# A change to a kernel

A Trainium2 kernel in Tile. Each change is traced through the code before it is run; then its result is given, and at the end why.

## The inputs

From the reference program:

~~~python
D_MODEL = 1024
BATCH = 1
SEQ = 2048
DEPTH = 1
N_META = 16
GRID_W = 64
HEAD_DIM = 128
N_Q_HEADS = 4
N_KV_HEADS = 2
Q_GROUP = N_Q_HEADS // N_KV_HEADS
ATTN_W = N_Q_HEADS * HEAD_DIM
KV_W = N_KV_HEADS * HEAD_DIM
N_FOURIER_GROUPS = 4
FOURIER_GROUP_W = 128
FOURIER_W = N_FOURIER_GROUPS * FOURIER_GROUP_W
MIX_W = ATTN_W + FOURIER_W
IN_PROJ_W = ATTN_W + 2 * KV_W + FOURIER_W
D_FF = 4 * D_MODEL
Q_BLOCK = 128
ROPE_THETA = 10000.0
ROPE_AXIS_DIM = HEAD_DIM // 2
RMS_EPS = 1e-6
kernel_name = 'hymba_axial_gqa_fnet_encoder_block'
_drawn_inputs = setup_inputs
def setup_inputs(seed: int = 0) -> dict:
    key = jax.random.key(seed)
    ks = jax.random.split(key, 16)
    f32 = jnp.float32
    def gain(k, shape):
        return 1.0 + 0.02 * jax.random.normal(k, shape, f32)
    x = jax.random.normal(ks[0], (BATCH, SEQ, D_MODEL), f32)
    meta_tokens = jax.random.normal(ks[1], (N_META, D_MODEL), f32)
    g_mix = gain(ks[2], (DEPTH, D_MODEL))
    w_in = jax.random.normal(ks[3], (DEPTH, D_MODEL, IN_PROJ_W), f32) * D_MODEL ** -0.5
    g_q = gain(ks[4], (DEPTH, HEAD_DIM))
    g_k = gain(ks[5], (DEPTH, HEAD_DIM))
    w_fourier = jax.random.normal(ks[6], (DEPTH, N_FOURIER_GROUPS, FOURIER_GROUP_W, FOURIER_GROUP_W), f32) * FOURIER_GROUP_W ** -0.5
    g_attn_out = gain(ks[7], (DEPTH, ATTN_W))
    g_fourier_out = gain(ks[8], (DEPTH, FOURIER_W))
    w_out = jax.random.normal(ks[9], (DEPTH, MIX_W, D_MODEL), f32) * MIX_W ** -0.5
    g_mlp = gain(ks[10], (DEPTH, D_MODEL))
    w_up = jax.random.normal(ks[11], (DEPTH, D_MODEL, D_FF), f32) * D_MODEL ** -0.5
    w_down = jax.random.normal(ks[12], (DEPTH, D_FF, D_MODEL), f32) * D_FF ** -0.5
    g_final = gain(ks[13], (D_MODEL,))
    return {'x': x, 'meta_tokens': meta_tokens, 'g_mix': g_mix, 'w_in': w_in, 'g_q': g_q, 'g_k': g_k,
            'w_fourier': w_fourier, 'g_attn_out': g_attn_out, 'g_fourier_out': g_fourier_out, 'w_out': w_out,
            'g_mlp': g_mlp, 'w_up': w_up, 'w_down': w_down, 'g_final': g_final}
def setup_inputs(seed=0):
    import zlib
    import numpy as np
    out = dict(_drawn_inputs(seed))
    spreads = {}
    factors = {'g_q': 5.227,
     'g_k': 4.577,
     'g_attn_out': 5.432,
     'g_fourier_out': 5.578,
     'g_mlp': 3.862,
     'g_final': 2.742}
    for name, (base, spread) in spreads.items():
        noise = np.random.default_rng([zlib.crc32(name.encode()), seed]).standard_normal(out[name].shape)
        drawn = base * np.exp(spread * noise) if base else spread * noise
        out[name] = __import__('jax').numpy.asarray(drawn.astype(out[name].dtype))
    for name, factor in factors.items():
        out[name] = (out[name] * factor).astype(out[name].dtype)
    return out
~~~

## The kernel

This version passes the check below. Parts that the changes do not touch are left out, as marked.

~~~python
import itertools
import math
from contextlib import ExitStack, nullcontext
import numpy as np
import concourse.bass as bass
import concourse.tile as tile
from concourse import mybir
from concourse._compat import with_exitstack
F32 = mybir.dt.float32
R32 = mybir.dt.float32r
AF = mybir.ActivationFunctionType
ALU = mybir.AluOpType
AX = mybir.AxisListType
PSUM = bass.MemoryType.PSUM
DRAM = bass.MemoryType.DRAM
P = 128
D = 1024
SEQ = 2048
META = 16
L = SEQ + META
# ... lines 21 to 24 left out
NG = 4
FF = 4096
KT = D // P
NT = SEQ // P
HALF = L // 2
QUART = HALF // 2
REM = 96
MR = 96
CH = QUART // 2
CHP = 272
EPS = 1e-6
BLOCKS = [(0, 2), (2, 2), (4, 2), (6, 2)]
NATIVE = 2
LAG = 2
WAKE = 6
UNIT = 18 + LAG
# ... lines 41 to 48 stand in the diff
A_BUFS = 11
ISQ = 1.0 / math.sqrt(HD)
def f32v(ap):
    return ap.bitcast(F32)
class Split:
    def __init__(self, nc):
        self.nc = nc
    def __call__(self, hi, lo, src, scale=None):
        nc = self.nc
        if scale is None:
            self.high = nc.scalar.copy(hi, src)
            self.low = nc.vector.tensor_tensor(lo, src, f32v(hi), op=ALU.subtract)
        else:
            nc.scalar.activation(hi, src, AF.Copy, scale=scale)
            self.low = nc.vector.scalar_tensor_tensor(lo, src, scale, f32v(hi), op0=ALU.mult, op1=ALU.subtract)
def mm3(nc, out, a, b, first, last, chain=False):
    nc.tensor.matmul(out, a[0], b[0], start=first, stop=False, skip_group_check=chain)
    nc.tensor.matmul(out, a[0], b[1], start=False, stop=False, skip_group_check=chain)
    nc.tensor.matmul(out, a[1], b[0], start=False, stop=last, skip_group_check=chain)
def ins_of(x):
    return getattr(x, "ins", x)
def bc(ap, shape):
    return ap.broadcast_to(shape)
# ... lines 72 to 74 left out
class Lines:
    def __init__(self, pool, small):
        self.pool, self.small = pool, small
    def release(self):
        self.pool.release()
    def tile(self, shape, dt, **kw):
        size = 4 * math.prod(shape[1:])
        if size <= SMALL:
            return self.small.tile(list(shape), dt, **kw)
        if size % LINE == 0:
            return self.pool.tile(list(shape), dt, **kw)
        n = -(-size // LINE) * LINE // 4
        t = self.pool.tile([shape[0], n], dt, **kw)[:, :math.prod(shape[1:])]
        return t if len(shape) == 2 else t.rearrange("p (a b) -> p a b", a=shape[1])
class Small:
    def __init__(self, pool):
        self.pool, self.slots = pool, {}
    def tile(self, shape, dt, tag, bufs=1, **kw):
        size = max(self.slots.get(tag, (0, 0))[1], -(-4 * math.prod(shape[1:]) // 32) * 32)
        self.slots[tag] = (bufs, size)
        return self.pool.tile(shape, dt, tag=tag, bufs=bufs, **kw)
# ... lines 96 to 100 left out
def encoder_block(ctx: ExitStack, tc: tile.TileContext, x, meta, w_in, w_f,
                  w_out, w_up, w_down, g_fin, g_cols, g_rows, c_id, c_rope, c_dft, c_even, c_odd, c_rem, out):
    nc = tc.nc
    split = Split(nc)
# ... lines 105 to 107 left out
    small = Small(ctx.enter_context(tc.tile_pool(name="small", bufs=1)))
    const = Lines(ctx.enter_context(tc.tile_pool(name="const", bufs=1)), small)
    dram = ctx.enter_context(tc.tile_pool(name="dram", bufs=1, space=DRAM))
    mmp = ctx.enter_context(tc.tile_pool(name="mmp", bufs=4, space=PSUM))
    def bank(name, shape=(P, 512)):
        return mmp.tile(list(shape), F32, name=name, tag="mm")
    ey = Lines(ctx.enter_context(tc.tile_pool(name="ey", bufs=1)), small)
# ... lines 115 to 125 stand in the diff
        rows = META if j == "m" else P
        for a in range(1 if j == "m" else 2):
            t = tp.tile([P, D], F32, name=f"x_{j}_{a}", tag="x", bufs=3)
            src = meta if j == "m" else x[(2 * j + a) * P:(2 * j + a + 1) * P, :]
            nc.sync.dma_start(t[:rows], src)
            xs[j, a] = t
    load_x(0)
    cols = small.tile([P, 24], F32, name="cols", tag="cols")
    nc.sync.dma_start(cols, g_cols)
    ident = const.tile([P, P], F32, name="ident")
    nc.sync.dma_start(ident, c_id)
# ... lines 137 to 144 left out
    def rstd_of(pool, ss, n, width, tag, rows=P):
        ms = pool.tile([P, n], F32, name="ms_" + tag, tag="ms_" + tag, bufs=2 if pool is tp else 4)
        nc.vector.tensor_scalar(ms[:rows], ss, 1.0 / width, EPS, op0=ALU.mult, op1=ALU.add)
        rs = pool.tile([P, n], F32, name="rs_" + tag, tag="rs_" + tag, bufs=2 if pool is tp else 4)
        nc.gpsimd.tensor_tensor(rs[:rows], ms[:rows], mhalf[:rows, :n], op=ALU.pow)
        return rs
    q_d = [dram.tile([P, 2, NQ, 256], F32, name=f"q_d{b}") for b in range(8)]
    k_d = dram.tile([P, NKV, 2, SEQ + MR], F32, name="k_d")
    v_d = dram.tile([P, NKV, 2, NT, P], F32, name="v_d")
# ... lines 154 to 159 stand in the diff
    def t2k(name, shape, dt=R32):
        return tp.tile(list(shape), dt, name=name, tag="t2k", bufs=17)
    def wake():
        t = t2k("wake", [P, 512], F32)
        nc.vector.memset(t, 1.0)
        ps = bank("pwake")
        for _ in range(WAKE):
# ... lines 167 to 169 left out
    W = {}
    raws = {}
    def load_w(k, c0):
        raws[k, c0] = t2k(f"wraw{c0}_{k}", [P, 512], F32)
        nc.sync.dma_start(raws[k, c0], w_in[k * P:(k + 1) * P, c0:c0 + 512])
    def split_w(k, c0):
        pool, w = (wu, 512) if c0 == 1024 else (wqk, 1024)
        if (k, w) not in W:
            W[k, w] = [pool.tile([P, w], R32, name=f"w{h}{w}_{k}") for h in "hl"]
        c = slice(c0 % 1024, c0 % 1024 + 512)
        split(W[k, w][0][:, c], W[k, w][1][:, c], raws.pop((k, c0)), c_mix(k))
    hT = {}
    LAST = SEQ // 256 - 1
    early = {}
    def norm_x(j, a):
        rows = META if j == "m" else P
        t = xs[j, a]
        ss = tp.tile([P, 2], F32, name=f"ss_{j}_{a}", tag="ss", bufs=2)
        for h in range(2):
            junk = tbank(f"jk_{j}_{a}_{h}")
            nc.scalar.activation(junk[:rows], t[:rows, h * 512:(h + 1) * 512], AF.Square,
                                 accum_out=ss[:rows, h:h + 1])
# ... lines 192 to 195 left out
    def norm_first():
        ss = tp.tile([P, 2, 2], F32, name="ss_0", tag="ss", bufs=2)
        for h in range(2):
            for a in range(2):
# ... lines 200 to 202 left out
                else:
                    nc.vector.scalar_tensor_tensor(junk, v, 1.0, v, op0=ALU.mult, op1=ALU.mult,
                                                   accum_out=ss[:, a, h:h + 1])
# ... lines 206 to 215 left out
    def prep(j):
# ... lines 217 to 221 left out
        if j == LAST:
            norm_x("m", 0)
            pm = tbank("pt_m", (P, KT, META))
        hT[j] = []
        for kk in range(KT // 2):
            yield
            ps = tbank(f"pt_{j}_{kk}")
            for i in range(2):
                for a in range(2):
# ... lines 231 to 245 stand in the diff
        if j == LAST - 1:
            load_x("m")
    def h_op(j, k, sl):
        if j == "m":
# ... lines 250 to 302 stand in the diff
        got = {}
        todo = [(c, a) for c in chunks for a in range(n_a)]
        if outer:
            for c, a in todo:
                got[c, a] = bank(f"p{c}_{j}_{a}")
            for k in range(KT):
                for c, a in todo:
                    c0 = 0 if c == "q" else 512
                    mm3(nc, got[c, a][:rows], h_op(j, k, slice(a * P, a * P + rows)), w_op(k, c0, c0 + 512),
                        k == 0, k == KT - 1)
            yield got
        else:
            for a in range(n_a):
                for c in chunks:
                    ps = got[c, a] = bank(f"p{c}_{j}_{a}")
                    c0 = 0 if c == "q" else 512
                    for k in range(KT):
                        mm3(nc, ps[:rows], h_op(j, k, slice(a * P, a * P + rows)), w_op(k, c0, c0 + 512),
                            k == 0, k == KT - 1)
                    yield got
    def post(j, a, pq, pkv):
        m = j == "m"
        rows = MR if m else P
        t = NT if m else 2 * j + a
        cs = tp.tile([P, 2, P], F32, name=f"cs_{t}", tag="cs", bufs=1)
        nc.sync.dma_start(cs[:rows], c_rope[t * P:t * P + rows, :, :])
        cg = tp.tile([P, 2, 2, P], F32, name=f"cg_{t}", tag="cg", bufs=1)
        for i in range(2):
            nc.gpsimd.tensor_tensor(cg[:rows, i], cs[:rows], gqk[:rows, i], op=ALU.mult)
        ss = tp.tile([P, 6], F32, name=f"sq_{t}", tag="sqs", bufs=2)
        qn = tp.tile([P, 6, P], F32, name=f"qn_{t}", tag="qn")
# ... lines 334 to 344 stand in the diff
            ps = (pq if i == 0 else pkv)[:rows, :(a1 - a0) * P]
            shape = [rows, a1 - a0, P]
            nc.vector.tensor_tensor(qn[:rows, a0:a1], ps.rearrange("p (h e) -> p h e", e=P),
                                    bc(rs[:rows, a0 - h0:a1 - h0].rearrange("p (h o) -> p h o", o=1), shape),
                                    op=ALU.mult)
            nc.vector.tensor_tensor(t1[:rows, a0:a1], qn[:rows, a0:a1], bc(cg[:rows, i, 0:1, :], shape), op=ALU.mult)
            t2 = tp.tile([P, 4, P], F32, name=f"t2_{t}_{i}", tag="t2", bufs=1)
            v5 = lambda ap: ap.rearrange("p h (a s e) -> p h a s e", a=2, s=2)
            nc.vector.tensor_tensor(v5(t2[:rows, :a1 - a0]), v5(qn[:rows, a0:a1])[:, :, :, ::-1, :],
                                    bc(v5(cg[:rows, i, 1:2, :]), [rows, a1 - a0, 2, 2, 32]), op=ALU.mult)
            nc.vector.tensor_tensor(qn[:rows, a0:a1], t1[:rows, a0:a1], t2[:rows, :a1 - a0], op=ALU.add)
        vt = t2k(f"vt_{t}", [P, 2, 2, P])
        vr = tp.tile([P, 2, P], F32, name=f"vr_{t}", tag="vr", bufs=1)
        nc.scalar.copy(vr[:rows], pkv[:rows, 256:].rearrange("p (g e) -> p g e", g=2))
        if m:
            vs, hi = f32v(vt[:, :, 0, :]), vt[:, :, 1, :]
            nc.vector.memset(vs[:rows], 0.0)
            nc.scalar.copy(hi[:rows], vr[:rows])
            for o in (0, 32):
                nc.vector.tensor_copy(vs[o:o + META], f32v(hi[o:o + META]))
            nc.vector.tensor_tensor(vs[64:64 + META], vr[64:64 + META], f32v(hi[64:64 + META]), op=ALU.subtract)
            nc.sync.dma_start(v_m, vs[:rows])
        else:
            split(vt[:, :, 0, :], vt[:, :, 1, :], vr)
            nc.sync.dma_start(v_n[:, :, t, :], vr)
            nc.sync.dma_start(v_d[:, :, :, t, :].rearrange("p g l e -> p (g l) e"),
                              f32v(vt.rearrange("p g l e -> p (g l) e")))
        for _ in range(4 if j == 0 else 1):
            yield
        if not m:
            ps = tbank(f"ptq_{t}")
            for h in range(4):
                nc.tensor.transpose(ps[:, h * P:(h + 1) * P], qn[:, h, :], ident)
            qt = tp.tile([P, 2, NQ, P], R32, name=f"qt_{t}", tag="qt", bufs=1)
            v = ps.rearrange("p (h n) -> p h n", h=4)
            split(qt[:, 0], qt[:, 1], v)
            nc.sync.dma_start(q_d[t // 2].rearrange("p l h n -> p (l h) n")[:, :, (t % 2) * P:(t % 2 + 1) * P],
                              f32v(qt.rearrange("p l h n -> p (l h) n")))
        yield
        ps = tbank(f"ptk_{t}")
        for g in range(NKV):
            nc.tensor.transpose(ps[:, g * P:g * P + rows], qn[:rows, 4 + g, :], ident[:rows, :rows])
        kt = t2k(f"kt_{t}", [P, NKV, 2, P])
        v = ps[:, :NKV * P].rearrange("p (g n) -> p g n", g=2)[:, :, :rows]
        split(kt[:, :, 0, :rows], kt[:, :, 1, :rows], v)
# ... lines 390 to 392 left out
    def drain(*gens):
        gens = list(gens)
        while gens:
            for g in list(gens):
                try:
                    next(g)
                except StopIteration:
                    gens.remove(g)
    for k in range(4):
        load_w(k, 0)
        load_w(k, 512)
    drain(prep(0))
    for k in range(KT):
        if k >= 4:
            load_w(k, 0)
            load_w(k, 512)
        for c0 in (0, 512):
            with ExitStack() as behind:
                for i in ("hl" if k or c0 else ("x00", "x11")):
                    behind.enter_context(tc.issue_after(early[i]))
# ... lines 413 to 421 stand in the diff
    nc.sync.dma_start(wf, w_f.rearrange("g c d -> c g d"))
    cw = [mid.tile([P, NG, P], F32, name=f"cw{i}") for i in range(2)]
    def chan_dft():
        for i in range(2):
            ps = bank(f"pcw{i}")
            nc.tensor.matmul(ps, cs_t[:, i, :], wf.rearrange("p g d -> p (g d)"), start=True, stop=True)
# ... lines 428 to 448 stand in the diff
        full, rest = ROWS[tr]
        return (EV, UA, EV, UA)[tr], full, rest, len(full) // 2 if tr < 2 else len(full)
    def load_tables(tr):
        src, full, rest, n_tab = sources(tr)
        rem = ft.tile([P, NG, REM], F32, name=f"rem{tr}", tag="rem", bufs=1)
        nc.vector.memset(rem, 0.0)
        for o in (0, 32, 64):
            for lo, hi in rest:
                nc.vector.tensor_copy(rem[:, :, o:o + hi - lo], src[:, :, lo:hi])
                o += hi - lo
        tabs = []
        for nt in list(range(n_tab)) + [len(full)]:
            rows = P if nt < n_tab else REM
            raw = ft.tile([P, TW], F32, name=f"traw{tr}_{nt}", tag="traw", bufs=3)
            nc.sync.dma_start(raw[:rows], (c_even[tr, nt] if tr < 2 else c_odd[tr - 2, nt]) if rows == P else c_rem[tr])
            raw = raw.rearrange("p (c n) -> p c n", c=2)
            hi = ft.tile([P, 2, CHP], R32, name=f"thi{tr}_{nt}", tag="thi", bufs=T_BUFS[1])[:, :, :CH]
            with ExitStack() as behind:
                for i in last_acts:
                    behind.enter_context(tc.issue_after(i))
                nc.scalar.copy(hi[:rows], raw[:rows])
                if rows == P:
                    lo = ft.tile([P, 2, CHP], R32, name=f"tlo{tr}_{nt}", tag="tlo", bufs=T_BUFS[0])[:, :, :CH]
                    nc.vector.tensor_tensor(lo, raw, f32v(hi), op=ALU.subtract)
                    tabs.append((hi, lo))
                else:
                    nc.vector.tensor_tensor(hi[32:64], raw[32:64], f32v(hi[32:64]), op=ALU.subtract)
                    tabs.append(hi)
        tables[tr] = tabs, rem
    def transform(tr):
        src, full, rest, n_tab = sources(tr)
        if tr not in tables:
            load_tables(tr)
        tabs, rem = tables[tr]
        acts = []
        for nt in range(len(full) + 1):
            rows = P if nt < len(full) else REM
            ps = bank(f"pa{tr}_{nt}", (P, NG, P))
            for g in range(NG):
                a = src[:, g, full[nt]:full[nt] + P] if rows == P else rem[:, g, :]
                nc.tensor.matmul(ps[:rows, g, :], a, cw[tr % 2][:, g, :],
                                 start=True, stop=True)
            hi = fp.tile([P, NG, P], R32, name=f"ahi{tr}_{nt}", tag="ahi", bufs=F_BUFS[1])
            cp = nc.scalar.copy(hi[:rows], ps[:rows])
            if rows == P:
# ... lines 494 to 501 stand in the diff
                last_acts[:] = [ins_of(cp), ins_of(sb)]
        def product(g, c):
            ps = bank(f"py{tr}_{g}_{c}", (P, CH))
            for q in range(n_tab):
                hi, lo = acts[q + c * n_tab if tr < 2 else q]
                mm3(nc, ps, (hi[:, g, :], lo[:, g, :]), (tabs[q][0][:, c], tabs[q][1][:, c]), q == 0, False)
# ... lines 508 to 559 stand in the diff
        got = []
        if e0 < m:
            got.append((t0, o0 + e0, e0, min(e1, m) - e0))
        if e1 > m:
            s = max(e0, m)
            got.append((t1, o1 + s - m, s, e1 - s))
        return got
    def fourier():
        for par in range(2):
            pc = transform(2 * par)
            yield
            C = {}
            for g in range(NG):
                for c in range(2):
                    ps = pc(g, c)
                    C[g, c] = fp.pool.tile([P, CHP], F32, name=f"C{par}_{g}_{c}", tag="C", bufs=8)[:, :CH]
                    nc.scalar.copy(C[g, c], ps)
                yield
            sn = transform(2 * par + 1)
            yield
            for g in range(NG):
                for c in range(2):
                    ps = sn(g, c)
                    i0, step = (c * CH, 1) if par else (1 + c, 2)
                    m0 = -(min(i0 - 8, 0) // step)
                    e0, e1 = i0 + step * m0 - 8, i0 + step * (CH - 1) - 8
                    (t, col, _, n), = y_runs(par, e0, e1 + 1)
                    nc.vector.tensor_tensor(t[:, g, col:col + n:step], C[g, c][:, m0:], ps[:, m0:], op=ALU.subtract)
                    m1 = CH - 1 if (par == 0 and c == 1) else CH
                    e1 = SEQ // 2 - par - i0
                    e0 = e1 - step * (m1 - 1)
# ... lines 591 to 601 stand in the diff
    def misc(name, shape=(P, 512)):
        return app.tile(list(shape), F32, name=name, tag="misc")
    KVG = {}
    KC = 4 * P
    KCP = 640
    def load_k(b, g):
        kts = []
        for c in range(4):
            n = KC + (MR if c == 3 else 0)
            kt = ap.tile([P, 2, KCP if c == 3 else KC], R32, name=f"kt_{b}_{g}_{c}", tag=f"KT{c // 3}",
# ... lines 612 to 632 left out
    def attention():
# ... lines 634 to 636 left out
        def start(u):
            b, g = units[u]
            native = u < NATIVE
            q = (ap if u else ap2).tile([P, 2, 2, 256], R32, name=f"q_{u}", tag="q" if u else "acc", bufs=1)
# ... lines 641 to 644 left out
                load_v(b, g, native)
            q = q.rearrange("p l h n -> p l (h n)")
            state[u] = dict(q=(q[:, 0], q[:, 1]), S=[], k=KVG["k"][1], v=KVG["v"][2], native=native)
        def scores(u, i):
            s = state[u]
            nm = f"{u}_{i}"
# ... lines 651 to 660 stand in the diff
                s["S"].append(S)
                nc.scalar.copy(S[:rows], ps[:rows])
                M = s["M"] = s["M"][:, 0]
                nc.vector.tensor_tensor(M[:rows], M[:rows], S[:rows], op=ALU.max)
                return
            if i % 2 == 0:
                s["S"].append(ap.tile([P, 2, 512], F32, name="S_" + nm, tag="S", bufs=S_BUFS))
            S = s["S"][-1]
            nc.scalar.copy(S[:, i % 2], ps)
            if i == 3:
                M = s["M"] = ap.tile([P, 2, 512], F32, name=f"M_{u}", tag="M", bufs=1)
                nc.vector.tensor_tensor(M, s["S"][0], S, op=ALU.max)
            elif i % 2 and i > 3:
                M = s["M"]
# ... lines 675 to 694 left out
        def softmax(u, i):
            s = state[u]
            nm = f"{u}_{i}"
            vt = s["v"]
            if i == NT:
                S = s["S"][-1][:MR]
# ... lines 701 to 712 left out
            S = s["S"][j]
# ... lines 714 to 725 left out
                nc.vector.tensor_tensor(acc, s["S"][0], p, op=ALU.add)
# ... lines 727 to 738 left out
        def finish(u):
# ... lines 740 to 748 left out
            hl = ap.tile([P, 2, 512], R32, name=f"ohl_{u}", tag="M", bufs=1)
# ... lines 750 to 767 left out
        for u in range(len(units)):
# ... lines 769 to 774 left out
                if nx and i >= LAG:
                    scores(u + 1, i - LAG)
                yield
            if nx:
                stats(u + 1)
            if u < TURNS:
# ... lines 781 to 787 stand in the diff
        nc.sync.dma_start(raw, w_out[512 + k * P:512 + (k + 1) * P, h * 512:(h + 1) * 512])
        wt[k, h] = tuple(keep.tile([P, 512], R32, name=f"wf{e}{k}_{h}") for e in "hl")
        split(*wt[k, h], raw, c_fo(k))
    def out_f():
        xts, ops = {}, {}
        def load(t):
            xts[t] = op_.tile([P, D], F32, name=f"xo_{t}", tag="xo", bufs=2)
            nc.sync.dma_start(xts[t], x[t * P:(t + 1) * P, :])
        def rows(t):
            hi = op_.tile([P, NG, P], R32, name=f"yh_{t}", tag="yh", bufs=2)
            lo = op_.tile([P, NG, P], R32, name=f"yl_{t}", tag="yl", bufs=2)
            sq = op_.tile([P, NG, P], F32, name=f"ysq_{t}", tag="ysq", bufs=2)
            for par in range(2):
                for src, col, e, n in y_runs(par, 64 * t, 64 * t + 64):
# ... lines 802 to 838 left out
    class Att:
# ... lines 840 to 843 left out
        def upto(self, steps):
            while self.n < min(steps, self.cap):
                self.n += 1
                if next(self.gen, "end") == "end":
                    self.n = 1 << 30
    att = Att()
    def wtile(src, name, scale=None):
        raw = wp.tile([P, 512], F32, name="wr_" + name, tag="wr", bufs=3)
        nc.sync.dma_start(raw, src)
        hi = wp.tile([P, 512], R32, name="wh_" + name, tag="wh", bufs=4)
        lo = wp.tile([P, 512], R32, name="wl_" + name, tag="wl", bufs=4)
        split(hi, lo, raw, scale)
        return hi, lo
    need = [1 + TURNS + UNIT * 2 * (b0 + n) for b0, n in BLOCKS]
    def mix(gen, n, a0, a1, skip=0):
        i = 0
        for _ in gen:
# ... lines 861 to 866 stand in the diff
        for i, _ in enumerate(gen):
            if i >= n and todo:
                with ExitStack() as behind:
                    for j in last_acts:
                        behind.enter_context(tc.issue_after(j))
# ... lines 872 to 878 stand in the diff
    wp = Lines(tc.alloc_tile_pool(name="wp", bufs=1, reuse_waits="tile"), small)
# ... lines 880 to 887 stand in the diff
    atp = Lines(tc.alloc_tile_pool(name="atp", bufs=1, reuse_waits="tile"), small)
    mp = Lines(tc.alloc_tile_pool(name="mp", bufs=1, reuse_waits="tile"), small)
    H, MT = {}, {}
    def a_tile(name, dt=F32):
        return mp.tile([P, 512], dt, name=name, tag="a", bufs=A_BUFS)
    SC = {}
    def out_a(b, beside=iter(())):
        b0, n = BLOCKS[b]
        T = 2 * n
        H[b] = hs = []
        for t in range(T):
            h = hps[b == 1].tile([P, D], F32, name=f"h_{b}_{t}", tag="h", bufs=4)
            nc.sync.dma_start(h, h_d[2 * b0 + t])
            hs.append(h)
        ps = misc(f"pas_{b}", (P, T))
# ... lines 903 to 905 left out
        ss = mp.tile([P, 4], F32, name=f"ass_{b}", tag="ass", bufs=1)
# ... lines 907 to 909 left out
        A = (atp if b > 1 else ey).tile([P, 2, NQ, 512], R32, name=f"at_{b}", tag="at" if b > 1 else "e0")
# ... lines 911 to 913 left out
        part = []
        for half in range(2):
            c = slice(half * 512, (half + 1) * 512)
            pss = [bank(f"poa_{b}_{half}_{t}") for t in range(T)]
# ... lines 918 to 936 left out
            for t in range(T):
                nc.vector.scalar_tensor_tensor(hs[t][:, c], pss[t], ra[:, t:t + 1], hs[t][:, c],
                                               op0=ALU.mult, op1=ALU.add)
                nc.scalar.activation(a_tile(f"hj_{b}_{t}_{half}"), hs[t][:, c], AF.Square,
                                     accum_out=sums[t][:, half:half + 1])
                if half == 0:
                    part.append(mp.tile([P, 1], F32, name=f"hsm_{b}_{t}", tag="hsm", bufs=4))
# ... lines 944 to 957 left out
    def transposes(b):
        T = 2 * BLOCKS[b][1]
# ... lines 960 to 962 left out
        for kk in range(KT // 2):
            for k in (2 * kk, 2 * kk + 1):
                ps = app.tile([P, 512], F32, name=f"pmt_{b}_{k}", tag="S", bufs=2)
# ... lines 966 to 971 left out
        for kk in range(KT // 2):
# ... lines 973 to 977 left out
                ps = app.tile([P, 512], F32, name=f"pmt_{b}_{k}", tag="S", bufs=2)
# ... lines 979 to 984 left out
    def up(b, grp):
        N = 256 * BLOCKS[b][1]
        f0 = grp * 512
        pss = [bank(f"pup_{b}_{grp}_{f}") for f in range(4)]
# ... lines 989 to 1004 left out
        for f in range(4):
# ... lines 1006 to 1008 left out
            hl = tuple(a_tile(f"a{e}_{b}_{grp}_{f}", R32)[:, :N] for e in "hl")
# ... lines 1010 to 1012 left out
    def down(b, grp, halves=(0, 1)):
        T = 2 * BLOCKS[b][1]
# ... lines 1015 to 1021 left out
        for half in halves:
            c = slice(half * 512, (half + 1) * 512)
            pss = [bank(f"pdn_{b}_{grp}_{half}_{t}") for t in range(T)]
# ... lines 1025 to 1030 left out
            for t in range(T):
                nc.vector.scalar_tensor_tensor(H[b][t][:, c], pss[t], SC[b][:, t:t + 1], H[b][t][:, c],
                                               op0=ALU.mult, op1=ALU.add)
                if last:
                    nc.scalar.activation(a_tile(f"fj_{b}_{t}_{half}"), H[b][t][:, c], AF.Square,
                                         accum_out=sums[t][:, half:half + 1])
    def load_gfin(b, tiles=None, eng=nc.sync):
# ... lines 1038 to 1041 left out
    def final(b, gfin=None):
# ... lines 1043 to 1045 left out
        for t in range(2 * n):
            ss = MT[b, "f"][t]
# ... lines 1048 to 1055 left out
    def head(b):
        if b:
# ... lines 1058 to 1062 left out
            drain(tr)
# ... lines 1064 to 1069 left out
        todo = [b + 1]
        def ahead():
            if todo and att.n >= need[todo[0]] + 2:
                c = todo.pop()
                yield from out_a(c)
                if c == 2:
                    yield from flip_early(c)
        for grp in range(8 if b == 0 else 7):
            yield from up(b, grp)
            yield from ahead()
            if grp < 7 - b:
                yield from down(b, grp)
# ... lines 1082 to 1088 stand in the diff
    mix(head(1), n1, a1, a2)
    drain(down(1, 6))
    drain(out_a(3))
    ap2.release()
    ap.release()
    app.release()
    yp = tc.alloc_tile_pool(name="yp", bufs=4, space=PSUM)
# ... lines 1096 to 1098 left out
    s_d = [dram.tile([P, 7, 4, 512], F32, name=f"s_d{g}") for g in range(4)]
    sp = Lines(tc.alloc_tile_pool(name="sp", bufs=1, side="right", reuse_waits="tile"), small)
    ra = Lines(tc.alloc_tile_pool(name="ra", bufs=1, side="right", reuse_waits="tile"), small)
    rb = Lines(tc.alloc_tile_pool(name="rb", bufs=1, side="right", reuse_waits="tile"), small)
# ... lines 1103 to 1112 left out
                hi, lo = (sp.tile([P, 4, 256], R32, name=f"wu{e}{name}_{g}", tag="wu" + e, bufs=4) for e in "hl")
# ... lines 1114 to 1148 left out
        for hi, lo in zip(*tiles):
# ... lines 1150 to 1171 left out
    for _ in up(1, 7):
        next(fl, None)
    drain(fl)
# ... lines 1175 to 1178 left out
    drain(down(1, 7, (0,)))
# ... lines 1180 to 1182 left out
    drain(down(1, 7, (1,)))
    b_form("6", in_wp("6"), b22t)
    mp.release()
    sl = Lines(tc.alloc_tile_pool(name="sl", bufs=1, reuse_waits="tile"), small)
# ... lines 1187 to 1192 left out
    sl4 = Lines(tc.alloc_tile_pool(name="sl4", bufs=1, reuse_waits="tile"), small)
    b_form("4", in_pool(sl4, "4"), b21)
    ra.release()
    pc = Lines(tc.alloc_tile_pool(name="pc", bufs=1, side="right", reuse_waits="tile"), small)
# ... lines 1197 to 1224 left out
    for g in range(8):
        X, Y, p1, u2, p5, C = ({} for _ in range(6))
        def keep(name, p, t):
            nc.sync.dma_start(s_d[g // 2][:, ORDER.index(name), 2 * (g % 2) + p], t)
        for name in ORDER:
# ... lines 1230 to 1248 left out
            for p in range(2):
                nm = f"{g}_{p}"
# ... lines 1251 to 1277 left out
    drain(first)
# ... lines 1279 to 1285 left out
    dn = Lines(tc.alloc_tile_pool(name="dn", bufs=1, reuse_waits="tile"), small)
    RING = {"a": (dn, 8)}
    def down_operands():
        for g in range(4):
            raw, S, loads = {}, {}, []
            def load(i, j):
                raw[i, j] = []
                for h in range(2):
                    r = dn.tile([P, 2, 512], F32, name=f"d{i}{j}_{g}_{h}", tag=f"d{i}{j}", bufs=2)
                    r0 = g * 1024 + h * 512 + (i - 1) * 256
                    eng = nc.sync if g else nc.gpsimd
                    eng.dma_start(r, w_down[r0:r0 + 256, (j - 1) * 512:j * 512].rearrange("(p r) d -> r p d", r=P))
                    raw[i, j].append(r)
            def stationary(name):
                S[name] = []
                for h in range(2):
                    r = dn.tile([P, 2, 512], F32, name=f"a{name}_{g}_{h}", tag="ar", bufs=5)
                    eng = nc.sync if g else nc.gpsimd
# ... lines 1304 to 1310 left out
            def form(name, src):
                got = []
# ... lines 1313 to 1346 left out
            t1, t3, t4 = raw[1, 1], raw[1, 2], raw[2, 1]
# ... lines 1348 to 1374 left out
    part = [small.tile([P, 1], F32, name=f"epm_{t}", tag=("rs_m2", "ms_m")[t // 4], bufs=4) for t in range(8)]
# ... lines 1376 to 1382 left out
    def norm(t, half, share=None):
        end = norm_part(t, sums[t][:, half:half + 1] if share is None else share)
# ... lines 1385 to 1388 left out
    def store(t, half, rs):
# ... lines 1390 to 1392 left out
        for h, w in ((half, v), (1 - half, z)):
            eng = nc.scalar if t == 7 and w is z else nc.sync
# ... lines 1395 to 1403 left out
    for g in range(4):
        X, Y = {}, {}
        last = g == 3
        for name in ORDER:
            (a0, b0), (a1, b1) = (lambda f: ((f[0], f[1]), (f[2], f[3])))(ready.pop(0))
            o0, half = WHERE[name]
            end = last and name in "374"
# ... lines 1411 to 1421 left out
            def add(t):
# ... lines 1423 to 1439 left out
            if not (last and name == "4"):
                for t in range(4):
                    products(t)
                if "b" not in RING:
                    sp.release()
                    dr = Lines(tc.alloc_tile_pool(name="dr", bufs=1, side="right", reuse_waits="tile"), small)
# ... lines 1446 to 1472 left out
    rows = []
# ... lines 1474 to 1512 left out
    for tr in range(4):
# ... lines 1514 to 1530 left out
    return np.eye(P, dtype=np.float32), rope, dft, np.stack(full[:2]), np.stack(full[2:]), np.stack(rem)
# ... lines 1532 to 1535 left out
    rows = [f(np.asarray(inputs[n])[0]) for n in ('g_q', 'g_k') for f in (lambda g: g, swap)]
    return np.ascontiguousarray(np.concatenate(cols).T), np.concatenate(rows)[None]
def kernel(**inputs):
# ... lines 1539 to 1546 left out
    for name, a in named:
        arrays[name] = a
        args.append(nc.dram_tensor(name, a.shape, mybir.dt.from_np(a.dtype), kind="ExternalInput").ap())
    args.append(nc.dram_tensor("out_dram", (1, SEQ, D), F32, kind="ExternalOutput").ap())
# ... lines 1551 to 1554 left out
~~~

## The check

Each version is built for the chip and then run in the instruction-level simulator with its race detector on. The run must end, and the outputs must be finite and agree with the reference within bounds. A version can fail by a data race, a semaphore race, a deadlock, NaN or inf, wrong values, a read of memory that it has not written, or a refusal by the build. The simulator fills memory that was never written with NaN and refuses most reads of bytes that still belong to an earlier tile. Tile gives a tile its slot at its first write; tiles of one tag take their slots in the order in which the code first writes them, while other ready work may be reordered; a deadlock over slots is found when the kernel is built.

## Change 1, to the kernel above

~~~diff
--- before.py
+++ after.py
@@ -41,8 +41,11 @@
 TURNS = 3
 LEAD = 4
 AHEAD = 30
-FLEAD = 30
-SKIP = 5
+ULEAD = 62
+FLEAD = 84
+U_FIRST = 4
+ALEAD = 20
+HG_BUFS = 6
 T_BUFS = (5, 6)
 F_BUFS = (6, 7)
 S_BUFS = 8
@@ -115,11 +118,11 @@
     UA = ey.tile([P, NG, 1040], F32, name="UA", tag="e0")
     EV = ey.tile([P, NG, 1040], F32, name="EV", tag="e1")
     mid = Lines(tc.alloc_tile_pool(name="mid", bufs=1), small)
+    wu = Lines(tc.alloc_tile_pool(name="wu", bufs=1), small)
     edge = ctx.enter_context(tc.tile_pool(name="edge", bufs=1, side="right"))
     edge.tile([P, EDGE], F32, name="edge")
     tp = Lines(tc.alloc_tile_pool(name="p1", bufs=2, side="right"), small)
     wqk = Lines(tc.alloc_tile_pool(name="wqk", bufs=1, side="right"), small)
-    wu = Lines(tc.alloc_tile_pool(name="wu", bufs=1, side="right"), small)
     trp = tc.alloc_tile_pool(name="trp", bufs=4, space=PSUM)
     xs = {}
     def load_x(j):
@@ -154,6 +157,7 @@
     v_n = dram.tile([P, NKV, NT, P], F32, name="v_n")
     v_m = dram.tile([MR, NKV, P], F32, name="v_m")
     h_d = [dram.tile([P, D], F32, name=f"h_d{t}") for t in range(NT)]
+    u_d = [dram.tile([P, KT, 2, 512], F32, name=f"u_d{b}") for b in range(4)]
     m_d = dram.tile([P, KT, 512], F32, name="m_d")
     def tbank(name, shape=(P, 512)):
         return trp.tile(list(shape), F32, name=name, tag="tr")
@@ -231,15 +235,16 @@
                     k = 2 * kk + i
                     nc.tensor.transpose(ps[:, i * 256 + a * P:i * 256 + (a + 1) * P],
                                         xs[j, a][:, k * P:(k + 1) * P], ident)
-            hi, lo = (t2k(f"ht{e}_{j}_{kk}", [P, 2, 256 + (META if j == LAST else 0)]) for e in "hl")
-            split(hi[:, :, :256], lo[:, :, :256], ps.rearrange("p (i n) -> p i n", i=2))
+            hi, lo = (t2k(f"ht{e}_{j}_{kk}", [P, 2, 256]) for e in "hl")
+            split(hi, lo, ps.rearrange("p (i n) -> p i n", i=2))
+            for e, t in enumerate((hi, lo)):
+                nc.sync.dma_start(u_d[j // 2][:, 2 * kk:2 * kk + 2, e, j % 2 * 256:j % 2 * 256 + 256], f32v(t))
             if (j, kk) == (0, 0):
                 early["h"], early["l"] = ins_of(split.high), ins_of(split.low)
-            if j == LAST:
-                if kk == 0:
-                    for k in range(KT):
-                        nc.tensor.transpose(pm[:, k, :], xs["m", 0][:META, k * P:(k + 1) * P], ident[:META, :META])
-                split(hi[:, :, 256:], lo[:, :, 256:], pm[:, 2 * kk:2 * kk + 2, :])
+            if j == LAST and kk == 0:
+                for k in range(KT):
+                    nc.tensor.transpose(pm[:, k, :], xs["m", 0][:META, k * P:(k + 1) * P], ident[:META, :META])
+                split(hm[:, :, 0], hm[:, :, 1], pm)
             hT[j].append((hi, lo))
         if 0 < j < LAST:
             load_x(j + 1)
@@ -250,53 +255,20 @@
             return tuple(h[:, k % 4, :] for h in hT["m"][k // 4])
         hi, lo = hT[j][k // 2]
         return hi[:, k % 2, sl], lo[:, k % 2, sl]
+    hm = wu.tile([P, KT, 2, META], R32, name="hm")
     def spread_m():
-        shape = [P, 2, MR // META, META]
+        shape = [P, 4, MR // META, META]
         hT["m"] = []
         for kq in range(KT // 4):
             tiles = [t2k(f"ht{e}_m_{kq}", [P, 4, MR]) for e in "hl"]
-            for i in range(2):
-                for t, src, eng in zip(tiles, hT[LAST][2 * kq + i], (nc.scalar.copy, nc.vector.tensor_copy)):
-                    eng(t[:, 2 * i:2 * i + 2].rearrange("p k (r n) -> p k r n", n=META),
-                        bc(f32v(src[:, :, 256:]).rearrange("p k (r n) -> p k r n", r=1), shape))
+            for e, (t, eng) in enumerate(zip(tiles, (nc.scalar.copy, nc.vector.tensor_copy))):
+                eng(t.rearrange("p k (r n) -> p k r n", n=META),
+                    bc(f32v(hm[:, 4 * kq:4 * kq + 4, e]).rearrange("p k (r n) -> p k r n", r=1), shape))
             hT["m"].append(tiles)
     def w_op(k, c0, c1):
         w = W[k, 512 if c0 >= 1024 else 1024]
         c = slice(c0 % 1024, c0 % 1024 + c1 - c0)
         return w[0][:, c], w[1][:, c]
-    def proj_u(j):
-        n = 256 + META if j == LAST else 256
-        n0 = META + 256 * j
-        for cp in range(0, NG, 2):
-            if j == LAST:
-                pss = [bank(f"pu_{j}_{cp + c}", (P, 1, n)) for c in range(2)]
-            else:
-                pss = [(tbank if j == 0 and cp == 0 else bank)(f"pu_{j}_{cp}", (P, 2, n))]
-            for c in range(2):
-                cc = 1024 + (cp + c) * P
-                o = pss[c][:, 0] if j == LAST else pss[0][:, c]
-                for k in range(KT):
-                    mm3(nc, o, w_op(k, cc, cc + P), h_op(j, k, slice(0, n)), k == 0, k == KT - 1)
-                yield
-            for c, ps in enumerate(pss):
-                g = slice(cp + c, cp + c + 1) if j == LAST else slice(cp, cp + 2)
-                if j < 4:
-                    nc.scalar.copy(UA[:, g, n0:n0 + 256], ps)
-                    if j == 3:
-                        nc.vector.tensor_tensor(EV[:, g, 1025:1032], UA[:, g, 1025:1032],
-                                                UA[:, g, 1033:1040][:, :, ::-1], op=ALU.add)
-                        nc.vector.tensor_tensor(UA[:, g, 1025:1032], UA[:, g, 1025:1032],
-                                                UA[:, g, 1033:1040][:, :, ::-1], op=ALU.subtract)
-                        nc.vector.tensor_copy(EV[:, g, 1032:1033], UA[:, g, 1032:1033])
-                else:
-                    if j == LAST:
-                        nc.vector.tensor_copy(UA[:, g, 0:META], ps[:, :, 256:])
-                        nc.vector.tensor_copy(EV[:, g, 0:1], ps[:, :, 256:257])
-                    m1 = L - n0
-                    r = slice(m1 - 255, m1 + 1)
-                    y = ps[:, :, 0:256][:, :, ::-1]
-                    nc.vector.tensor_tensor(EV[:, g, r], UA[:, g, r], y, op=ALU.add)
-                    nc.vector.tensor_tensor(UA[:, g, r], UA[:, g, r], y, op=ALU.subtract)
     def proj_qkv(j, chunks=("q", "kv"), outer=False):
         n_a = 1 if j == "m" else 2
         rows = MR if j == "m" else P
@@ -334,11 +306,8 @@
         t1 = tp.tile([P, 6, P], F32, name=f"t1_{t}", tag="t1", bufs=1)
         h0 = 4 if m else 0
         src = lambda h: pq[:rows, h * P:(h + 1) * P] if h < 4 else pkv[:rows, (h - 4) * P:(h - 3) * P]
-        with ExitStack() as behind:
-            for i in first_acts if m else ():
-                behind.enter_context(tc.issue_after(i))
-            for h in range(h0, 6):
-                nc.scalar.activation(t1[:rows, h], src(h), AF.Square, accum_out=ss[:rows, h:h + 1])
+        for h in range(h0, 6):
+            nc.scalar.activation(t1[:rows, h], src(h), AF.Square, accum_out=ss[:rows, h:h + 1])
         rs = rstd_of(tp, ss[:rows, h0:], 6 - h0, HD, f"h{h0}", rows)
         parts = ([] if m else [(0, 4, 0)]) + [(4, 6, 1)]
         for a0, a1, i in parts:
@@ -413,9 +382,6 @@
                 split_w(k, c0)
     nc.sync.dma_start(gqk.rearrange("p i s e -> p (i s e)"), g_rows.broadcast_to([P, 4 * P]))
     load_x(1)
-    for k in range(KT):
-        load_w(k, 1024)
-        split_w(k, 1024)
     cs_t = t2k("cs_t", [P, 2, P], F32)
     nc.sync.dma_start(cs_t, c_dft.rearrange("t p e -> p t e"))
     wf = t2k("wf", [P, NG, P], F32)
@@ -428,21 +394,21 @@
             nc.scalar.copy(cw[i].rearrange("p g d -> p (g d)"), ps)
     pend = []
     def fold(src, g):
-        t = tp.tile([P, D], F32, name=f"fold{g}", tag="x", bufs=3)[:, :QUART]
+        t = hg.tile([P, TW], F32, name=f"fold{g}", tag="fold", bufs=2)[:, :QUART]
         low, high = src[:, g, 0:QUART], src[:, g, QUART + 1:HALF + 1][:, ::-1]
         nc.vector.tensor_tensor(t, low, high, op=ALU.add)
         nc.vector.tensor_tensor(high, low, high, op=ALU.subtract)
         nc.scalar.copy(low, t)
     def fold_even(src, g):
         n, a, z = (CH, 0, QUART) if src is EV else (CH - 1, QUART + 1, HALF - 1)
-        t = tp.tile([P, D], F32, name=f"folde{g}", tag="x", bufs=3)[:, :2 * n].rearrange("p (g n) -> p g n", g=2)
+        t = hg.tile([P, TW], F32, name=f"folde{g}", tag="fold", bufs=2)[:, :2 * n].rearrange("p (g n) -> p g n", g=2)
         g = slice(g, g + 2)
         low, high = src[:, g, a:a + n], src[:, g, z - n + 1:z + 1][:, :, ::-1]
         nc.vector.tensor_tensor(t, low, high, op=ALU.add)
         nc.vector.tensor_tensor(high, low, high, op=ALU.subtract)
         nc.scalar.copy(low, t)
     TW = 2 * CH
-    last_acts, first_acts = [], []
+    last_acts = []
     ROWS = _rows()
     tables = {}
     def sources(tr):
@@ -494,8 +460,6 @@
                 lo = fp.tile([P, NG, P], R32, name=f"alo{tr}_{nt}", tag="alo", bufs=F_BUFS[0])
                 nc.vector.tensor_tensor(lo, ps, f32v(hi), op=ALU.subtract)
                 acts.append((hi, lo))
-                if (tr, nt) == (0, 1):
-                    first_acts[:] = [ins_of(cp)]
             else:
                 sb = nc.vector.tensor_tensor(hi[64:96], ps[64:96], f32v(hi[64:96]), op=ALU.subtract)
                 acts.append(hi)
@@ -508,52 +472,103 @@
             nc.tensor.matmul(ps, acts[-1][:REM, g, :], tabs[-1][:REM, c], start=False, stop=True)
             return ps
         return product
+    def side(nxt=iter(())):
+        for g in list(pend):
+            if next(g, "end") == "end":
+                pend.remove(g)
+        next(nxt, None)
     for j in range(LAST + 1):
         nxt = prep(j + 1) if j < LAST else iter(())
-        def side():
-            for g in list(pend):
-                if next(g, "end") == "end":
-                    pend.remove(g)
-            next(nxt, None)
-        got = None
         if j == 0:
             for got in proj_qkv(0, outer=True):
-                side()
+                side(nxt)
             for a in range(2):
                 pend.append(post(0, a, got["q", a], got["kv", a]))
-            for _ in proj_u(0):
-                side()
         else:
             if j == 1:
                 chan_dft()
             if j == LAST:
-                for _ in proj_u(j):
-                    side()
                 spread_m()
-                for src in (EV, UA):
-                    for g in range(NG):
-                        fold(src, g)
-                    for g in range(0, NG, 2):
-                        fold_even(src, g)
-                wu.release()
-                ft = Lines(tc.alloc_tile_pool(name="ft", bufs=1, reuse_waits="tile"), small)
-                load_tables(0)
+            if 2 <= j < 6:
+                for k in (2 * j - 4, 2 * j - 3):
+                    load_w(k, 1024)
+                    split_w(k, 1024)
             a = 0
             for n, got in enumerate(proj_qkv(j)):
-                side()
+                side(nxt)
                 if n % 2:
                     pend.append(post(j, a, got["q", a], got["kv", a]))
                     a += 1
-            if j != LAST:
-                for _ in proj_u(j):
-                    side()
         for _ in nxt:
             pass
     for got in proj_qkv("m", ("kv",)):
         side()
     pend.append(post("m", 0, None, got["kv", 0]))
     wqk.release()
-    fp = Lines(tc.alloc_tile_pool(name="fp", bufs=1, reuse_waits="tile"), small)
+    hg = Lines(tc.alloc_tile_pool(name="hg", bufs=1, reuse_waits="tile"), small)
+    def u_meta():
+        ps = bank("pum")
+        for k in range(KT):
+            nc.tensor.matmul(ps[:2 * META], hm[:, k].rearrange("p l n -> p (l n)"), W[k, 512][0], start=k == 0, stop=False,
+                             skip_group_check=True)
+            nc.tensor.matmul(ps[:META], hm[:, k, 0], W[k, 512][1], start=False, stop=k == KT - 1, skip_group_check=True)
+        um = hg.tile([P, 512], F32, name="um")
+        nc.scalar.copy(um[:2 * META], ps[:2 * META])
+        both = hg.tile([P, 64], F32, name="both")
+        nc.vector.tensor_tensor(both[:2 * META, :META], ident[:2 * META, :META], ident[:2 * META, META:2 * META], op=ALU.add)
+        pt = bank("pumt", (P, NG, META))
+        for g in range(NG):
+            nc.tensor.matmul(pt[:, g], um[:2 * META, g * P:(g + 1) * P], both[:2 * META, :META], start=True, stop=True)
+        nc.vector.tensor_copy(UA[:, :, 0:META], pt)
+        nc.vector.tensor_copy(EV[:, :, 0:1], pt[:, :, 0:1])
+    def u_stage():
+        todo = []
+        for n, part in enumerate(([(0, g) for g in range(NG)], [(1, g) for g in range(NG)],
+                                  [(b, g) for b in (2, 3) for g in (0, 1)], [(b, g) for b in (2, 3) for g in (2, 3)])):
+            ps = {bg: bank(f"pu_{n}_{i}") for i, bg in enumerate(part)}
+            for k in range(KT):
+                h = {}
+                for b in sorted({b for b, _ in part}):
+                    h[b] = hg.tile([P, 2, 512], R32, name=f"hu_{n}_{b}_{k}", tag="hu", bufs=HG_BUFS)
+                    nc.sync.dma_start(f32v(h[b]), u_d[b][:, k])
+                for b, g in part:
+                    mm3(nc, ps[b, g], w_op(k, 1024 + g * P, 1024 + (g + 1) * P), (h[b][:, 0], h[b][:, 1]),
+                        k == 0, k == KT - 1, True)
+                    if k == KT - 1:
+                        n0 = META + 512 * b
+                        y = ps[b, g]
+                        if b < 2:
+                            nc.scalar.copy(UA[:, g, n0:n0 + 512], y)
+                        else:
+                            r = slice(L - n0 - 511, L - n0 + 1)
+                            y = y[:, ::-1]
+                            nc.vector.tensor_tensor(EV[:, g, r], UA[:, g, r], y, op=ALU.add)
+                            nc.vector.tensor_tensor(UA[:, g, r], UA[:, g, r], y, op=ALU.subtract)
+                if todo:
+                    f, *of = todo.pop(0)
+                    f(*of)
+                yield
+            if n == 1:
+                nc.vector.tensor_tensor(EV[:, :, 1025:1032], UA[:, :, 1025:1032], UA[:, :, 1033:1040][:, :, ::-1], op=ALU.add)
+                nc.vector.tensor_tensor(UA[:, :, 1025:1032], UA[:, :, 1025:1032], UA[:, :, 1033:1040][:, :, ::-1],
+                                        op=ALU.subtract)
+                nc.vector.tensor_copy(EV[:, :, 1032:1033], UA[:, :, 1032:1033])
+            if n > 1:
+                g = part[0][1]
+                todo += [(fold, src, i) for src in (EV, UA) for i in (g, g + 1)]
+                todo += [(fold_even, src, g) for src in (EV, UA)]
+        for f, *of in todo:
+            f(*of)
+            yield
+    us = u_stage()
+    for i in range(U_FIRST):
+        side()
+        if i == 1:
+            u_meta()
+        next(us)
+    drain(*pend)
+    trp.release()
+    tp.release()
     YE, YO = (509, EV, 0, UA, QUART + 1), (508, EV, QUART + 1, UA, 0)
     def y_runs(par, e0, e1):
         m, t0, o0, t1, o1 = YO if par else YE
@@ -591,11 +606,6 @@
                     (t, col, _, n), = y_runs(par, e0, e1 + 1)
                     nc.vector.tensor_tensor(t[:, g, col:col + n:step][:, ::-1], C[g, c][:, :m1], ps[:, :m1], op=ALU.add)
                 yield
-    four = fourier()
-    next(four)
-    drain(*pend)
-    trp.release()
-    tp.release()
     app = tc.alloc_tile_pool(name="app", bufs=1, space=PSUM)
     ap = Lines(tc.alloc_tile_pool(name="ap", bufs=1, side="right", reuse_waits="tile"), small)
     ap2 = Lines(tc.alloc_tile_pool(name="ap2", bufs=1, side="right", reuse_waits="tile"), small)
@@ -651,10 +661,7 @@
             rows = P if i < NT else MR
             c = min(i // 4, 3)
             kt, k0 = s["k"][c], i * P - c * KC
-            if u == 0 and i % 2:
-                ps = bank("s_" + nm)
-            else:
-                ps = app.tile([P, 512], F32, name="s_" + nm, tag="S", bufs=2)
+            ps = app.tile([P, 512], F32, name="s_" + nm, tag="S", bufs=2)
             mm3(nc, ps[:rows], (kt[:, 0, k0:k0 + rows], kt[:, 1, k0:k0 + rows]), s["q"], True, True)
             if i == NT:
                 S = ap.tile([P, 512], F32, name="S_" + nm, tag="Sm", bufs=1)
@@ -781,7 +788,7 @@
                 yield
             finish(u)
             yield
-    HELD = 5
+    HELD = 0
     wt = {}
     def weights(pool, bufs, k, h, keep):
         raw = pool.tile([P, 512], F32, name=f"wfr{k}_{h}", tag="wr", bufs=bufs)
@@ -861,6 +868,13 @@
             i += 1
             att.upto(int(a0 + (a1 - a0) * min(1.0, max(0, i - skip) / (n - skip))))
         att.upto(a1)
+    mix(us, 38 - U_FIRST, 0, ULEAD)
+    hg.release()
+    wu.release()
+    ft = Lines(tc.alloc_tile_pool(name="ft", bufs=1, reuse_waits="tile"), small)
+    load_tables(0)
+    fp = Lines(tc.alloc_tile_pool(name="fp", bufs=1, reuse_waits="tile"), small)
+    four = fourier()
     of_ = Lines(tc.alloc_tile_pool(name="of", bufs=1, side="right", reuse_waits="tile"), small)
     def with_weights(gen, n):
         todo = [(k, h) for k in range(NG // 2) for h in range(2)]
@@ -872,7 +886,7 @@
                     weights(of_, 1, *todo.pop(0), of_)
             yield
         assert not todo
-    mix(with_weights(four, 9), 19, 0, FLEAD, SKIP - 1)
+    mix(with_weights(four, 10), 20, ULEAD, FLEAD)
     fp.release()
     ft.release()
     mid.release()
@@ -880,8 +894,8 @@
     hp0 = Lines(tc.alloc_tile_pool(name="hp0", bufs=1, reuse_waits="tile"), small)
     op_ = Lines(tc.alloc_tile_pool(name="op", bufs=1, reuse_waits="tile"), small)
     of = out_f()
-    mix(itertools.islice(of, 34 - HELD), 34 - HELD, FLEAD, need[0])
-    mix(of, HELD, need[0], need[0] + LEAD)
+    mix(itertools.islice(of, 34 - HELD), 34 - HELD, FLEAD, need[0] + ALEAD)
+    mix(of, HELD, need[0] + ALEAD, need[0] + ALEAD + LEAD)
     of_.release()
     op_.release()
     hps = hp0, Lines(tc.alloc_tile_pool(name="hp1", bufs=1, reuse_waits="tile"), small)
@@ -1082,7 +1096,7 @@
                 yield from ahead()
         assert not todo
     n0, n1 = 8 + 2 + 8 * 15 + 8, 8 + 8 * 13 + 8 + 4
-    a0, a2 = need[0] + LEAD, need[3] + 1
+    a0, a2 = need[0] + ALEAD + LEAD, need[3] + 1
     a1 = a0 + (a2 - a0) * n0 // (n0 + n1)
     att.cap = need[0] + AHEAD
     mix(head(0), n0, a0, a1)
~~~

### Trace

1. Hunks in order.
 - Constants: `ULEAD`, `FLEAD`, `U_FIRST` and `ALEAD` pace the generators, `HG_BUFS` is the slot count of tag `hu`; `SKIP` goes.
 - `wu` moves from the right side to the left.
 - `u_d` is four DRAM tiles `[P, KT, 2, 512]`.
 - `prep` writes every `hi`/`lo` to `u_d`; meta columns go to `hm` instead of the tail of `ht`.
 - `spread_m` reads `hm`; `proj_u` is deleted.
 - `post` loses its `issue_after` block.
 - The column 1024 weights load at j = 2 to 5.
 - `fold`/`fold_even` take tag `fold` in `hg`.
 - The j loop loses all `proj_u` yields; `side` takes `nxt`.
 - `u_meta` and `u_stage` use tag `mm` (4 banks) and `hu` (6 slots).
 - `trp`/`tp` release later relative to the u work; scores use only `app` tag `S`; mix counts change.

2. DRAM layout. `u_d[j // 2][:, 2 * kk:2 * kk + 2, e, ...]` has shape [P, 2, 256], as does `f32v(t)`. For j = 3 it writes block 1, columns 256:512. The read `u_d[b][:, k]` is [P, 2, 512], equal to `hu`. Every byte is written by the pairs j = 2b, 2b+1, e = 0, 1, kk = 0..3.

3. Is the mirror right? For b = 2, n0 = 1040 and L = 2064, so r = 513:1025, 512 columns. For b = 3, n0 = 1552 and r = 1:513. Blocks 0 and 1 fill 16:528 and 528:1040. The middle 1025:1032 pairs with 1039 down to 1033. Columns 0:16 come from `u_meta`. All correct.

4. `u_meta` sums. `ps[:32]` takes [hi; lo] times Whi, and `ps[:16]` adds hi times Wlo. `both` is two stacked identities, so `pt` is hi·Whi + hi·Wlo + lo·Whi, the three products of `mm3`. The four `start=True` groups in `pt` do not accumulate across each other, so clearing bits over the bank costs no data, which is the Trainium skill's PSUM rule on the zero region. The sizes at which `Lines` goes to `Small` stand in omitted lines.

5. Can `pum` get a bank at i == 1? `pu_0_0..3` hold all four `mm` slots from i = 0. `pum` waits for one; the k = 1..7 matmuls already own their slots and can be issued ahead of it, then the copies free banks. `u_meta` writes UA 0:16 and the copies write 16:528, disjoint. No cycle shows on exact ranges. Generator count: 4 × 8 + 6 = 38, agreeing with `38 - U_FIRST` after the four first steps.

6. Removing `proj_u` also removed `side()` calls, so the interleaving of `post` is run by hand. `post(0, ·)` has `for _ in range(4 if j == 0 else 1): yield`. Its steps are: 1 computes qn and vt; 2, 3, 4 are empty; 5 writes `ptq`; 6 writes `ptk`. For j > 0 the steps are: 1 computes, 2 `ptq`, 3 `ptk`.

7. j = 0 after the change: `proj_qkv(0, outer=True)` yields once, `side(nxt)` runs while `pend` is empty, then `post(0,0)` and `post(0,1)` are appended. `for _ in nxt: pass` does not advance `pend`. Before the change, four `proj_u(0)` yields gave them steps 1 to 4 here.

8. j = 1, four yields with sides s1 to s4.
 - s1: `post(0,0)` and `post(0,1)` step 1, writing qn_0 and qn_1.
 - s2: their step 2; `post(1,0)` is appended afterwards (n = 1).
 - s3: their step 3; `post(1,0)` step 1, writing qn_2.
 - s4: their step 4; `post(1,0)` step 2, writing `ptq_2` by `nc.tensor.transpose(ps[...], qn[:, h, :], ident)`.
 - j = 2, s5: `post(0,0)` step 5, writing `ptq_0`. s6: `ptk_0`.

9. Slots of `qn`: `tp.tile([P, 6, P], F32, name=f"qn_{t}", tag="qn")` names no bufs, and `tp` has `bufs=2`. qn_0 and qn_1 fill both. qn_2 can take a slot only when qn_0 or qn_1 has had its last access. For qn_0 those are the transposes into `ptq_0` (s5) and `ptk_0` (s6); for qn_1, `ptq_1` and `ptk_1`, in the same sides.

10. Could reordering rescue this, as in step 5? There the later work owned its slots. Here `ptq_0` is a new tile of tag `tr`, and tiles of one tag are first written in code order. The order of `tr` is ..., pt_2_0 and pt_2_1 (s2, s3), `ptq_2` (s4), pt_2_2, pt_2_3, `ptq_0` (s5). `ptq_0` must therefore follow the first write of `ptq_2`, which reads qn_2. The chain is: qn_2 waits for qn_0's or qn_1's slot, that for `ptq_0`/`ptq_1`, those for `ptq_2`'s turn, and `ptq_2` for qn_2. It is closed.

11. Would it have been open before? With s1 to s4 spent in `proj_u(0)`, `ptq_0` comes at the first side of j = 1 and `ptk_0` at the second, while qn_2 is first written at the third. Both readers come first, so no cycle. The delay of 4 fitted exactly the removed yields.

12. Other places: in j = 0, `t2k` would hold 8 hT[0] + `cs_t` + `wf` + 8 for j = 1 = 18 against 17, but hT[0] is finished at the single yield, so it frees. `chan_dft` asks for `pcw0` before the posts of j = 0 read their banks in code order; those reads own their inputs and can run ahead. Neither adds a cycle.

13. Weighing: values, shapes and DRAM coverage hold. The slot cycle between `qn` (2 slots) and `tr` order depends on no timing and comes in the second iteration of the j loop. The forecast is a deadlock over slots, expected when the kernel is built.

Verdict before the run: it deadlocks (chance of passing: 6 in 100).

### Result

The version deadlocked.

~~~text
DeadlockException: Deadlock detected!
Tile x_3_1_762 (needed by I-763, InstDMACopy from kernel.py::133) is waiting for a slot of tag 'x' of pool 'p1' (bufs=3); all of that tag's slots are held by x_2_0_468, x_2_1_470, x_3_0_760.
Tile cs_4_976 (needed by I-977, InstDMACopy from kernel.py::300) is waiting for a slot of tag 'cs' of pool 'p1' (bufs=1); all of that tag's slots are held by cs_3_826.
Tile cg_3_828 (needed by I-829, InstTensorTensor from kernel.py::303) is waiting for a slot of tag 'cg' of pool 'p1' (bufs=1); all of that tag's slots are held by cg_2_660.
Tile qn_2_664 (needed by I-676, InstTensorTensor from kernel.py::316) is waiting for a slot of tag 'qn' of pool 'p1' (bufs=2); all of that tag's slots are held by qn_0_509, qn_1_544.
Tile t1_3_833 (needed by I-834, InstActivation from kernel.py::310) is waiting for a slot of tag 't1' of pool 'p1' (bufs=1); all of that tag's slots are held by t1_2_665.
Tile pq_2_0_776 (needed by I-777, InstMatmult from kernel.py::68) is waiting for a slot of tag 'mm' of pool 'mmp' (bufs=4); all of that tag's slots are held by pkv_1_0_597, pkv_1_1_704, pq_1_0_478, pq_1_1_633.
If the tiles on a line above must be live at the same time, raise bufs= for their tag or give some of them another tag.
  line 1565, in kernel: with _tile.TileContext(nc) as tc:
~~~

## Trying a fix

Steps 8 to 10 already found it: `qn_2_664` waits while `qn_0_509` and `qn_1_544` fill the 2 slots of `qn`, their transposes stuck behind `ptq_2`. The wait of 4 yields in `post`, sized for the deleted `proj_u(0)`, must become the 1 of other blocks.

~~~diff
--- before.py
+++ after.py
@@ -339,6 +339,5 @@
             nc.sync.dma_start(v_d[:, :, :, t, :].rearrange("p g l e -> p (g l) e"),
                               f32v(vt.rearrange("p g l e -> p (g l) e")))
-        for _ in range(4 if j == 0 else 1):
-            yield
+        yield
         if not m:
             ps = tbank(f"ptq_{t}")
~~~

In j = 1 the second side now writes `ptq_0` and `ptq_1`, and the third writes `ptk_0` and `ptk_1` before `qn_2`, so both readers precede each reuse. At most 16 `ht` tiles and a transient one share the 17 `t2k` slots; earlier `ht` tiles free as their products finish. The remaining risk is a fault hidden later: `pum` waiting for an `mm` bank, or pool space in left-out lines. A pass is more likely than not. Chance of passing: 79 in 100.

The patched version passed the check.

The run confirms that one `yield` in `post` opens the slot cycle; the patched version was not run on a chip. The patch cures the fault and drops only three empty steps for j = 0, so nothing of the change is given up. "At most 16 `ht` tiles and a transient one" is not a full count of what shares the `t2k` slots: `cs_t`, `wf`, the raw weights of `load_w`, `vt` and `kt` use that tag too. Tiles fit because earlier ones free.

## Why change 1 failed

The rule that decides the case comes from the check's statement: tiles of one tag are first written in the order of the code. So a slot's last readers must not write a tile that stands, in its own tag, behind one whose writer needs that slot. The message prints only the waits; the link through tag `tr` is inferred from the code. Before the change the four yields of `proj_u(0)`, each with a `side()`, used up the delay in `post` and so protected these lines.

On a chip. The build stops while the instructions are being ordered, so no program exists and nothing reaches a chip.

The trace in hindsight. The forecast of a deadlock was right. Step 10 decided it, on the schedule of steps 7 to 9, and those steps hold. The message confirms the holders named in step 9. It also shows `mm` held by the four banks of j = 1, so step 12's doubt about `pcw0` did not stop the build. The patched version keeps the code cleared in steps 2 to 5 and passes, which supports those closures. Step 4 left the `Small` sizes to omitted lines. One item of step 1 is false: `trp` and `tp` are released earlier relative to the u work, not later. Before the change all of `proj_u` stood ahead of their release; now only the first 4 of the 38 steps of `u_stage` do. The forecast did not rest on it.

To carry over. When a change removes yields from an interleaved generator schedule, recount every delay written as a number of yields: list the first writes of each rotating tag in code order, and check that the last readers of a slot's old tile do not write a tile that stands, in its own tag, behind one written by a reader of the tile waiting for that slot.
